# A change to a kernel

A Trainium2 kernel in Tile. Each change is traced through the code before it is run; then its result is given, and at the end why.

## The inputs

From the reference program:

~~~python
D_MODEL = 1024
BATCH = 1
SEQ = 1024
DEPTH = 1
HEAD_DIM = 64
D_MIX = D_MODEL
DIFF_HEADS = (3 * D_MIX) // (8 * HEAD_DIM)
DIFF_DV = HEAD_DIM
DIFF_DK = HEAD_DIM // 2
DSA_HEADS = (3 * D_MIX) // (8 * HEAD_DIM)
DSA_DH = HEAD_DIM
DSA_LATENT = 2 * HEAD_DIM
N_IDX_HEADS = 8
D_IDX = 64
DSA_TOPK_MAX = 256
RET_HEADS = D_MIX // HEAD_DIM - DIFF_HEADS - DSA_HEADS
RET_DK = HEAD_DIM
RET_DV = HEAD_DIM
RET_CHUNK = 128
Q_BLOCK = 128
ROPE_BASE = 10000.0
NORM_EPS = 1e-6
NEG = -1e30
IDX_SCALE = (N_IDX_HEADS ** -0.5) * (D_IDX ** -0.5)
IN_SIZES = (
    DIFF_HEADS * 2 * DIFF_DK,
    DIFF_HEADS * 2 * DIFF_DK,
    DIFF_HEADS * DIFF_DV,
    DSA_HEADS * DSA_DH,
    DSA_LATENT,
    N_IDX_HEADS * D_IDX,
    D_IDX,
    N_IDX_HEADS,
    RET_HEADS * RET_DK,
    RET_HEADS * RET_DK,
    RET_HEADS * RET_DV,
    D_MIX,
)
IN_COLS = sum(IN_SIZES)
kernel_name = "hymba_style_diff_dsa_retention_trunk"
_drawn_inputs = setup_inputs
def setup_inputs(seed: int = 0) -> dict:
    key = jax.random.key(seed)
    ks = jax.random.split(key, 11)
    f32 = jnp.float32
    x = jax.random.normal(ks[0], (BATCH, SEQ, D_MODEL), f32)
    attn_norm = 1.0 + 0.02 * jax.random.normal(ks[1], (DEPTH, D_MODEL), f32)
    w_in = jax.random.normal(ks[2], (DEPTH, D_MODEL, IN_COLS), f32) * D_MODEL ** -0.5
    diff_lambda = 0.1 * jax.random.normal(ks[3], (DEPTH, 4, DIFF_DK), f32)
    diff_norm = 1.0 + 0.02 * jax.random.normal(ks[4], (DEPTH, DIFF_DV), f32)
    kv_norm = 1.0 + 0.02 * jax.random.normal(ks[5], (DEPTH, DSA_LATENT), f32)
    w_uk = jax.random.normal(ks[6], (DEPTH, DSA_HEADS, DSA_DH, DSA_LATENT), f32) * DSA_LATENT ** -0.5
    w_uv = jax.random.normal(ks[7], (DEPTH, DSA_HEADS, DSA_LATENT, DSA_DH), f32) * DSA_LATENT ** -0.5
    ret_norm = 1.0 + 0.02 * jax.random.normal(ks[8], (DEPTH, RET_DV), f32)
    w_out = jax.random.normal(ks[9], (DEPTH, D_MIX, D_MODEL), f32) * (D_MIX ** -0.5) * (2 * DEPTH) ** -0.5
    final_norm = 1.0 + 0.02 * jax.random.normal(ks[10], (D_MODEL,), f32)
    return {"x": x, "attn_norm": attn_norm, "w_in": w_in, "diff_lambda": diff_lambda,
            "diff_norm": diff_norm, "kv_norm": kv_norm, "w_uk": w_uk, "w_uv": w_uv,
            "ret_norm": ret_norm, "w_out": w_out, "final_norm": final_norm}
def setup_inputs(seed=0):
    import zlib
    import numpy as np
    out = dict(_drawn_inputs(seed))
    spreads = {}
    factors = {'attn_norm': 4.254,
     'diff_lambda': 3.831,
     'diff_norm': 8.0,
     'kv_norm': 8.0,
     'ret_norm': 8.0,
     'final_norm': 2.922}
    for name, (base, spread) in spreads.items():
        noise = np.random.default_rng([zlib.crc32(name.encode()), seed]).standard_normal(out[name].shape)
        drawn = base * np.exp(spread * noise) if base else spread * noise
        out[name] = __import__('jax').numpy.asarray(drawn.astype(out[name].dtype))
    for name, factor in factors.items():
        out[name] = (out[name] * factor).astype(out[name].dtype)
    return out
~~~

## The kernel

This version passes the check below.

~~~python
import math
from contextlib import ExitStack
import numpy as np
import concourse.bass as bass
import concourse.tile as tile
from concourse import mybir
from concourse.masks import make_identity
F = mybir.dt.float32
FR = mybir.dt.float32r
BF = mybir.dt.bfloat16
I32 = mybir.dt.int32
AF = mybir.ActivationFunctionType
OP = mybir.AluOpType
PSUM = bass.MemoryType.PSUM
S = 1024
D = 1024
NB = 8
KC = 8
TOPK = 256
NEG = -1e30
EPS = 1e-6
LAM_INIT = 0.8 - 0.6 * math.exp(-0.3 * 0)
IDX_SCALE = (8 ** -0.5) * (64 ** -0.5)
C_DQ, C_DK, C_DV, C_SQ, C_CKV, C_IQ, C_IK, C_RQ, C_RK, C_RV, C_G = (
    0, 384, 768, 1152, 1536, 1664, 2176, 2248, 2504, 2760, 3016)
WA = 384 + 72
C_R = (C_RQ, C_RK, C_RV)
K = {'mk': 'up ky', 'mp': 's2 g5 g4', 'rt': ('hl', 'pq'), 's0': ('gg', 'gg', 'ag', 'gg', 'vg', 'gg', 'vg', 'vg'), 'xp': 2, 'bufs': (8, 3, 3, 5, 3, 4, 1), 'pp': (7,), 'rot': 0, 'order': 'g0 g1 k1 q1 k2', 'order2': 'q2 g2 rq g6 s0 ck g7 s1 M g3 rv rk | ', 'wd': 36, 'wt': 13, 'wg': 119, 'gw': 56, 'rw': 26, 'rx': 132, 'pw': 40, 'ow': 84, 'nf': 2, 'ev': 200, 'late': 8, 'de': ('aa', 'aa', 'aa'), 'da': 'ax', 'gd': (7, 4, 2), 'hlp': 'sqkk', 'tkp': '', 'vt': 'v', 'rs': 'x', 'nv': 1, 'dn': 'v', 'ws': 'gg', 'oe': ('av', 'gg'), 'one': 0, 'idx': (42, 40), 'iqs': 'iq2 iq3 q0 k0'}
NST, NP, NPQ, NW, NHL, NHALF, NY = K["bufs"]
def _tables():
    inv = (np.float32(10000.0) ** (-np.arange(32, dtype=np.float32) / np.float32(32))).astype(np.float32)
    ang = (np.arange(S, dtype=np.float32)[:, None] * inv[None, :]).astype(np.float32)
    trig = np.concatenate([np.cos(ang.astype(np.float64)), np.sin(ang.astype(np.float64))], 1)
    lg = np.log(1.0 - 2.0 ** (-5.0 - np.arange(4.0)))
    p = np.arange(S, dtype=np.float64)[:, None] + 1.0
    decay = np.concatenate([np.exp(p * lg), np.exp(-p * lg) * 64 ** -0.5], 1)
    return trig.astype(np.float32), decay.astype(np.float32)
def mix(*streams):
    live = [[g, float(total), 0.0] for g, total in streams]
    while live:
        s = min(live, key=lambda v: v[2] / v[1])
        try:
            c = next(s[0])
            s[2] += c
            yield c
        except StopIteration:
            live.remove(s)
def interleave(*streams):
    for _ in mix(*streams):
        pass
def drain(*gens):
    for g in gens:
        for _ in g:
            pass
class Trunk:
    def __init__(self, ctx, tc, ins, out):
        self.tc, self.nc = tc, tc.nc
        self.i, self.out = ins, out
        self.sb = ctx.enter_context(tc.tile_pool(name="sb", bufs=1))
        self.ps = ctx.enter_context(tc.tile_pool(name="ps", bufs=1, space=PSUM))
        self.dr = ctx.enter_context(tc.tile_pool(name="dr", bufs=1, space=bass.MemoryType.DRAM))
        self.n = 0
        self.late = []
        self.qd, self.gd, self.rt = {}, {}, {}
        self.yo = {c: self.dram(f"yo{c}", [128, S]) for c in (0, 1, 2)}
        self.gr = self.dram("gr", [2, 128, S])
        self.gd[6], self.gd[7] = self.gr[0], self.gr[1]
        self.yd = [self.dram(f"yd{j}", [8, 128, 512]) for j in range(2)]
    def name(self, base):
        self.n += 1
        return f"{base}{self.n}"
    def slot(self, base, shape, dt=F):
        return self.sb.tile(shape, dt, name=self.name(base), tag="st", bufs=NST)
    def ptile(self, n):
        return self.sb.tile([128, n], F, name=self.name("pp"), tag="p", bufs=NP)
    def half(self, base, shape=(128, 512), dt=F):
        return self.sb.tile(list(shape), dt, name=self.name(base), tag="h", bufs=NHALF)
    def dram(self, base, shape, dt=F):
        return self.dr.tile(shape, dt, name=base, tag=base)
    def const(self, base, shape, dt=F):
        return self.sb.tile(shape, dt, name=base, tag=base)
    def pS(self):
        return self.ps.tile([128, 1024], F, name=self.name("pS"), tag="S", bufs=2)
    def pB(self, shape=(128, 512)):
        return self.ps.tile(list(shape), F, name=self.name("pB"), tag="B", bufs=2)
    def pG(self, shape=(128, 512)):
        return self.ps.tile(list(shape), F, name=self.name("pG"), tag="G", bufs=2)
    def cp(self, eng, out, in_):
        if eng == "a":
            self.nc.scalar.activation(out, in_, AF.Copy)
        elif eng == "x":
            self.nc.any.tensor_copy(out=out, in_=in_)
        elif eng == "v":
            self.nc.vector.tensor_copy(out, in_)
        else:
            self.nc.gpsimd.tensor_scalar(out, in_, 1.0, 0.0, op0=OP.mult, op1=OP.add)
    def split(self, hi, lo, src, e1="a", e2="v"):
        self.cp(e1, hi, src)
        (self.nc.vector if e2 == "v" else self.nc.gpsimd).tensor_tensor(lo, src, hi.bitcast(F), OP.subtract)
    def mv(self, out, in_):
        self.nc.sync.dma_start(out.bitcast(F), in_.bitcast(F))
    def mm3(self, ps, wh, wl, xh, xl, start, stop):
        mm = self.nc.tensor.matmul
        mm(ps, wh, xh, start=start, stop=False)
        mm(ps, wh, xl, start=False, stop=False)
        mm(ps, wl, xh, start=False, stop=stop)
    def setup(self):
        nc, i = self.nc, self.i
        nc.scalar.preload_act_table_set("natural_log_exp_and_others")
        self.ident = self.const("ident", [128, 128])
        make_identity(nc, self.ident)
        self.gb = self.ptile(1024)
        nc.scalar.dma_start(self.gb, bass.AP(tensor=i["attn_norm"].tensor, offset=i["attn_norm"].offset,
                                             ap=[[0, 128], [1, 1024]]))
        self.x = {}
        for b in range(NB):
            self.x[b] = self.slot("x", [128, 1024])
            nc.sync.dma_start(self.x[b], i["x"][0, b * 128:(b + 1) * 128, :])
            if b == K["xp"] - 1:
                self.wide()
        self.uh = self.sb.tile([128, KC, S], FR, name="uh", tag="uh")
        self.ul = self.sb.tile([128, KC, S], FR, name="ul", tag="ul")
        self.cb = self.const("cb", [128, 1024], BF)
        nc.gpsimd.memset(self.cb, 0.0)
        nc.gpsimd.affine_select(out=self.cb[:, 896:], in_=self.cb[:, 896:], compare_op=OP.is_ge, fill=NEG,
                                base=0, pattern=[[-1, 128]], channel_multiplier=1)
        self.ct = self.const("ct", [128, 128])
        nc.vector.memset(self.ct, 1.0)
        self.bd = self.const("bd", [128, 128])
        nc.vector.memset(self.bd, 0.0)
        for a in range(2):
            nc.vector.memset(self.bd[a * 64:(a + 1) * 64, a * 64:(a + 1) * 64], 1.0)
    def setup_late(self):
        nc, i = self.nc, self.i
        def ld(out, in_):
            self.tc.keep_in_program_order(nc.sync.dma_start(out, in_))
        self.g2 = {}
        for key in ("diff_norm", "ret_norm"):
            t = self.const("c_" + key, [128, 1])
            for a in range(2):
                ld(t[a * 64:(a + 1) * 64, :], i[key].rearrange("o p -> p o"))
            self.g2[key] = t
        nc.vector.tensor_scalar(self.g2["diff_norm"], self.g2["diff_norm"], 1.0 - LAM_INIT, None, op0=OP.mult)
        self.kvg = self.const("kvg", [128, 1])
        ld(self.kvg, i["kv_norm"].rearrange("o p -> p o"))
        dl = self.half("dl", [128, 4, 32])
        ld(dl, bass.AP(tensor=i["diff_lambda"].tensor, offset=i["diff_lambda"].offset,
                       ap=[[0, 128], [32, 4], [1, 32]]))
        pr = self.half("pr", [128, 2, 32])
        nc.vector.tensor_tensor(pr, dl[:, 0:4:2, :], dl[:, 1:4:2, :], OP.mult)
        e = self.const("lam2", [128, 2])
        nc.vector.tensor_reduce(e, pr, axis=mybir.AxisListType.X, op=OP.add)
        nc.scalar.activation(e, e, AF.Exp)
        self.nlam = self.const("nlam", [128, 1])
        nc.vector.tensor_tensor(self.nlam, e[:, 1:2], e[:, 0:1], OP.subtract)
        nc.vector.tensor_scalar(self.nlam, self.nlam, -LAM_INIT, None, op0=OP.add)
        m1 = self.sb.tile([128, NB, 72], F, name="trigdec", tag="m1")
        self.trig, self.dec = m1[:, :, 0:64], m1[:, :, 64:72]
        ld(self.trig, i["trig"].rearrange("(b p) c -> p b c", p=128))
        ld(self.dec, i["decay"].rearrange("(b p) c -> p b c", p=128))
    def rstd_small(self, ss, n, tag):
        nc = self.nc
        w = ss.shape[1]
        t = self.sb.tile([128, 3, w], F, name=self.name("rs"), tag=tag, bufs=2)
        v, r, q = (t[:, j] for j in range(3))
        nc.vector.tensor_scalar(v, ss, 1.0 / n, EPS, op0=OP.mult, op1=OP.add)
        nc.scalar.activation(r, v, AF.Ln)
        nc.scalar.activation(r, r, AF.Exp, scale=-0.5)
        nc.vector.scalar_tensor_tensor(q, r, v, r, op0=OP.mult, op1=OP.mult)
        nc.vector.tensor_scalar(q, q, -0.5, 1.5, op0=OP.mult, op1=OP.add)
        nc.vector.tensor_tensor(r, r, q, OP.mult)
        return r
    def prep_a(self, b):
        nc = self.nc
        xt = self.x[b]
        junk = self.half("junk", [128, 1024], BF)
        ss = self.sb.tile([128, 1], F, name=self.name("ss"), tag="ss", bufs=2)
        nc.scalar.activation(junk, xt, AF.Square, accum_out=ss)
        r = self.rstd_small(ss, D, "rs1")
        nc.vector.scalar_tensor_tensor(xt, xt, r, self.gb, op0=OP.mult, op1=OP.mult)
    def prep_b(self, b):
        nc = self.nc
        xt = self.x.pop(b)
        p = self.pS()
        for k in range(KC):
            nc.tensor.transpose(p[:, k * 128:(k + 1) * 128], xt[:, k * 128:(k + 1) * 128], self.ident)
        pv = p.rearrange("p (k s) -> p k s", k=KC)
        sl = slice(b * 128, (b + 1) * 128)
        self.split(self.uh[:, :, sl], self.ul[:, :, sl], pv)
    def wtile(self, base, shape, dt=FR):
        return self.sb.tile([128] + shape, dt, name=self.name(base), tag="w", bufs=NW)
    def rtile(self, shape):
        return self.sb.tile([128] + shape, F, name=self.name("wr"), tag="wr", bufs=2)
    def wide(self):
        raws = []
        for k0 in range(0, KC, 2):
            tag, bufs = ("pq", NPQ) if k0 < 2 * NPQ else ("hl", NHL)
            raw = self.sb.tile([128, 2, WA], F, name=self.name("wr"), tag=tag, bufs=bufs)
            for a, b, c in ((0, 384, C_DV), (384, WA, C_IK)):
                self.nc.sync.dma_start(raw[:, :, a:b], self.i["w_in"][
                    0, k0 * 128:(k0 + 2) * 128, c:c + b - a].rearrange("(k p) c -> p k c", p=128))
            raws.append(raw)
        self.dvw = raws
    def wsplit(self, c0, w):
        hs, ls = [], []
        if w == WA:
            big = [self.sb.tile([128, 4, w], FR, name=self.name("wb"), tag="pt", bufs=2) for _ in range(2)]
            big += [self.sb.tile([128, 2, w], FR, name=self.name("wb"), tag="hl", bufs=NHL) for _ in range(2)]
            big += [self.wtile("wb", [2, w]) for _ in range(2)]
            hs = [big[k // 4][:, k % 4] for k in range(KC)]
            ls = [big[2 + k // 2][:, k % 2] for k in range(KC)]
            for k in range(KC):
                self.split(hs[k], ls[k], self.dvw[k // 2][:, k % 2], *K["s0"][k])
            return hs, ls
        n = 1024 // w
        for k0 in range(0, KC, n):
            h, l = (self.wtile("w" + x, [n, w]) for x in "hl")
            for j in range(0, n, n // 2):
                raw = self.rtile([n // 2, w])
                self.nc.sync.dma_start(raw, self.i["w_in"][0, (k0 + j) * 128:(k0 + j + n // 2) * 128,
                                                           c0:c0 + w].rearrange("(k p) c -> p k c", p=128))
                self.split(h[:, j:j + n // 2], l[:, j:j + n // 2], raw, *K["ws"])
            hs += [h[:, j] for j in range(n)]
            ls += [l[:, j] for j in range(n)]
        return hs, ls
    def evict(self, evac, *args):
        with self.tc.high_priority(offset=K["ev"]):
            evac(*args)
    def gemm(self, unit):
        kind, c0, width, evac = unit
        hs, ls = self.wsplit(c0, width)
        mm = self.nc.tensor.matmul
        for j in range(2 if kind == "b" else NB):
            n = 512 if kind == "b" else 128
            ps = self.pG((128, 512 if kind == "b" else width))
            sl = slice(j * n, (j + 1) * n)
            for k in range(KC):
                uh, ul = self.uh[:, k, sl], self.ul[:, k, sl]
                if kind == "b":
                    self.mm3(ps, hs[k], ls[k], uh, ul, k == 0, k == KC - 1)
                else:
                    mm(ps, uh, hs[k], start=k == 0, stop=False)
                    mm(ps, uh, ls[k], start=False, stop=False)
                    mm(ps, ul, hs[k], start=False, stop=k == KC - 1)
                if k == KC - 1:
                    self.evict(evac, j, ps)
                yield 0.64 if kind == "b" else 0.32 * width / 256
    def to_dram(self, key, n=2):
        r = 128 // n
        d = self.qd[key] = self.dram("q" + key, [n, 2, r, S])
        def evac(half, ps):
            sl = slice(half * 512, half * 512 + 512)
            t = self.sb.tile([128, 2, 512], FR, name=self.name("hl"), tag="hl", bufs=NHL)
            if key[:2] in K["hlp"]:
                nc = self.nc
                f, lo, hi = t[:, 1].bitcast(F), t[:, 1], t[:, 0]
                nc.scalar.activation(f, ps, AF.Copy)
                self.cp("g", hi, f)
                nc.gpsimd.tensor_tensor(lo, f, hi.bitcast(F), OP.subtract)
            else:
                self.split(t[:, 0], t[:, 1], ps)
            for g in range(n):
                self.nc.sync.dma_start(d[g][:, :, sl].rearrange("c p s -> p c s"), t[g * r:(g + 1) * r].bitcast(F))
        return evac
    def stack(self, key, g, order, c0=0, c1=S, q=None):
        n, _, r, _ = self.qd[key].shape
        if q is None:
            q = self.slot("st", [128, S], FR)
        d = self.qd[key][g]
        o = 0
        while o < len(order):
            two = order[o:o + 2] == "hl"
            src = d.rearrange("c p s -> (c p) s") if two else d["hl".index(order[o])]
            w = 2 if two else 1
            self.nc.sync.dma_start(q[o * r:(o + w) * r, c0:c1].bitcast(F), src[:, c0:c1])
            o += w
        return q
    def idx_scores(self, t):
        nc = self.nc
        if t == 0:
            self.sc, self.sct = {}, {}
            for grp in ((7,), (6,), (5,), (4, 2), (3,)):
                n = sum(128 * (b + 1) for b in grp)
                t_ = self.slot("sc", [128, 1024]) if grp != (3,) else self.const("sc3", [128, 512])
                self.sct[grp[0]] = t_
                o = 0
                for b in grp:
                    self.sc[b] = t_[:, o:o + 128 * (b + 1)]
                    o += 128 * (b + 1)
        for a in range(2):
            h = 2 * t + a
            q2 = self.stack(f"iq{t}", a, "hl")
            for b in range(NB - 1, 1, -1):
                n = 128 * (b + 1)
                p = self.pS()
                for c in range(0, n, 512):
                    e = min(n, c + 512)
                    qb = q2[:, b * 128:(b + 1) * 128]
                    nc.tensor.matmul(p[:, c:e], qb, self.kkh[:, c:e], start=True, stop=False)
                    nc.tensor.matmul(p[:, c:e], qb, self.kkl[:, c:e], start=False, stop=True)
                rel = self.ptile(n)
                nc.scalar.activation(rel, p[:, :n], AF.Relu)
                acc, iw = self.sc[b], self.iw[:, b, h:h + 1]
                if h == 0:
                    nc.vector.tensor_scalar(acc, rel, iw, None, op0=OP.mult)
                else:
                    nc.vector.scalar_tensor_tensor(acc, rel, iw, acc, op0=OP.mult, op1=OP.add)
                if h == 7:
                    nc.vector.tensor_tensor(acc[:, n - 128:], acc[:, n - 128:], self.cb[:, 896:], OP.add)
                yield n / 1024 * 1.2
    def topk(self):
        nc = self.nc
        gd = K["gd"]
        ga = tuple(b for b in range(7, 1, -1) if b not in gd)
        nv = {b: 128 * (b + 1) for b in range(2, NB)}
        sc = self.sc
        jv = self.sb.tile([128, 1024], BF, name="jv", tag="jv", bufs=1)
        ja = self.const("ja", [128, 1024], mybir.dt.int8)
        hb = self.sb.tile([128, 1024], BF, name="hb", tag="hb", bufs=1)
        nc.gpsimd.tensor_scalar(hb, sc[7].bitcast(BF)[:, 1::2], 1.0, 0.0, op0=OP.mult, op1=OP.add)
        cols = {b: j for j, b in enumerate(gd + ga)}
        nd_, nc_ = len(gd), len(cols)
        thr = self.const("thr", [128, nc_])
        for b, j in cols.items():
            nc.vector.memset(thr[:, j:j + 1], nv[b] - TOPK + 0.5 if b in gd else float(nv[b] - 2 * TOPK + 1))
        c = self.const("tk_c", [128, nc_], I32)
        m = self.const("tk_m", [128, nc_], I32)
        cnt = self.const("tk_n", [128, nc_])
        def count(b, t, op, bit=0):
            j = cols[b]
            nc.vector.tensor_scalar(jv[:, :nv[b]], hb if b == 7 and bit >= 16 else sc[b], t, 0.0, op0=op, op1=OP.add,
                                    accum_out=cnt[:, j:j + 1])
        def cut(b):
            return c[:, cols[b]:cols[b] + 1].bitcast(F)
        for b in gd + ga:
            count(b, 0.0, OP.is_ge)
            yield 0.8
        nc.vector.tensor_scalar(m, cnt, float(TOPK), -1.0, op0=OP.is_lt, op1=OP.mult)
        nc.vector.tensor_scalar(c, m, 1 << 30, None, op0=OP.bitwise_xor)
        for bit in range(30, -1, -1):
            nxt = (1 << bit) >> 1
            for b in ga:
                nc.scalar.activation(ja[:, :nv[b]], sc[b], AF.Sign, bias=cut(b), scale=-1.0,
                                     accum_out=cnt[:, cols[b]:cols[b] + 1])
            yield 0.8
            for b in gd:
                count(b, cut(b), OP.is_lt, bit)
            nc.vector.tensor_tensor(cnt, cnt, thr, OP.is_gt)
            nc.vector.tensor_scalar(m, cnt, float(1 << bit), float(nxt), op0=OP.mult, op1=OP.add)
            nc.vector.tensor_tensor(c, m, c, OP.bitwise_xor)
            yield 1.6
        w = self.const("tk_w", [128, 2, len(ga)])
        for b in ga:
            count(b, cut(b), OP.is_gt)
        cf = c[:, nd_:].bitcast(F)
        nc.vector.scalar_tensor_tensor(w[:, 0], cf, -1.0, cf, op0=OP.mult, op1=OP.max)
        nc.vector.tensor_scalar(w[:, 1], cnt[:, nd_:], float(TOPK), 2.0 ** -24 * (1 + 2.0 ** -10), op0=OP.is_ge,
                                op1=OP.mult)
        nc.vector.tensor_tensor(w[:, 0], w[:, 0], w[:, 1], OP.mult)
        nc.vector.tensor_tensor(cf, cf, w[:, 0], OP.add)
        yield 2.4
        A, C, T3 = (self.sct[b].bitcast(BF) for b in (7, 5, 3))
        self.bias = {0: self.cb[:, 896:], 1: self.cb[:, 768:], 7: A[:, :1024], 6: A[:, 1024:1920], 5: C[:, :768],
                     4: C[:, 768:1408], 3: T3[:, :512], 2: T3[:, 512:896]}
        self.cut = cut
    def ties(self, blocks):
        nc = self.nc
        for b in blocks:
            n, T = 128 * (b + 1), self.cut(b)
            sg = self.sb.tile([128, 1024], BF, name=self.name("sg"), tag="jv", bufs=1)[:, :n]
            eq = self.sb.tile([128, 1024], BF, name=self.name("eq"), tag="hb", bufs=1)[:, :n]
            pre = self.sc[b]
            nd = self.sb.tile([128, 1], F, name=self.name("nd"), tag="nd", bufs=2)
            nc.scalar.activation(sg, pre, AF.Sign, bias=T, scale=-1.0, accum_out=nd)
            nc.vector.tensor_scalar(eq, sg, 0.0, 1.0, op0=OP.is_equal, op1=OP.mult)
            nc.vector.tensor_tensor_scan(pre, eq, eq, 0.0, OP.add, OP.bypass)
            nc.vector.tensor_scalar(nd, nd, pre[:, n - 1:n], 0.5, op0=OP.add, op1=OP.mult)
            nc.vector.tensor_scalar(nd, nd, TOPK - n / 2.0, None, op0=OP.add)
            nc.vector.scalar_tensor_tensor(eq, pre, nd, sg, op0=OP.is_gt, op1=OP.add)
            nc.vector.tensor_scalar(self.bias[b], eq, 0.5, NEG, op0=OP.is_gt, op1=OP.mult)
            yield n / 1024 * 5
    def pair(self, tag, bufs):
        t = self.sb.tile([128, 2, 512], F, name=self.name(tag), tag=tag, bufs=bufs)
        return t[:, 0], t[:, 1]
    def rms_cs(self, y, tmp, p, gain, ones):
        nc = self.nc
        sq, v, r = tmp
        nc.scalar.activation(sq, y, AF.Square)
        nc.tensor.matmul(p, ones, sq, start=True, stop=True)
        nc.vector.tensor_scalar(v, p, 1.0 / (64 if ones is self.bd else 128), EPS, op0=OP.mult, op1=OP.add)
        nc.scalar.activation(r, v, AF.Ln)
        nc.scalar.activation(r, r, AF.Exp, scale=-0.5)
        nc.gpsimd.tensor_tensor(sq, r, r, OP.mult)
        nc.gpsimd.tensor_tensor(sq, sq, v, OP.mult)
        nc.gpsimd.tensor_scalar(sq, sq, -0.5, 1.5, op0=OP.mult, op1=OP.add)
        nc.vector.scalar_tensor_tensor(y, y, gain, r, op0=OP.mult, op1=OP.mult)
        nc.vector.tensor_tensor(y, y, sq, OP.mult)
    def raw_store(self, c, a, g, o):
        t = self.sb.tile([128, 128], F, name=self.name("yo"), tag="yo", bufs=NY)
        self.cp(K["rs"], t, o)
        for u in range(2):
            q = (2 * g + u) * 128
            self.nc.sync.dma_start(self.yo[c][a * 64:(a + 1) * 64, q:q + 128], t[u * 64:(u + 1) * 64])
    def finish(self, c, half, gain, bufs, p):
        nc = self.nc
        y, g, v, r = bufs
        hs = slice(half * 512, half * 512 + 512)
        nc.sync.dma_start(y, self.yo[c][:, hs])
        self.rms_cs(y, (g, v, r), p, self.g2[gain], self.bd)
        nc.sync.dma_start(v, self.gd[c][:, hs])
        nc.gpsimd.tensor_tensor(y, y, v, OP.mult)
        nc.sync.dma_start(self.yd[half][c], y)
    def ret_evac(self, key):
        nc = self.nc
        x = "qkv".index(key)
        if not hasattr(self, "rd"):
            self.rd = self.dram("rd", [128, NB, 3, 256])
        def evac(b, ps):
            t = self.sb.tile([128, 1024], F, name=self.name("rt"), tag="hl", bufs=NHL)
            dst = t[:, 512:768]
            if key == "v":
                nc.scalar.activation(dst, ps, AF.Copy)
            else:
                t12 = t[:, 0:512].rearrange("p (x h a c) -> p x h a c", x=2, h=4, a=2)
                t1, t2 = t12[:, 0], t12[:, 1]
                eng = nc.vector
                eng = nc.vector
                if K["rot"]:
                    nc.scalar.activation(t[:, 768:1024], ps, AF.Copy)
                    ps, eng = t[:, 768:1024], nc.gpsimd
                pv = ps.rearrange("p (h a c) -> p h a c", h=4, a=2)
                cs = self.trig[:, b, 0:32][:, None, None, :].to_broadcast([128, 4, 2, 32])
                sn = self.trig[:, b, 32:64][:, None, None, :].to_broadcast([128, 4, 2, 32])
                eng.tensor_tensor(t1, pv, cs, OP.mult)
                eng.tensor_tensor(t2, pv, sn, OP.mult)
                dv = dst.rearrange("p (h a c) -> p h a c", h=4, a=2)
                nc.gpsimd.tensor_tensor(dv[:, :, 0], t1[:, :, 0], t2[:, :, 1], OP.subtract)
                nc.gpsimd.tensor_tensor(dv[:, :, 1], t2[:, :, 0], t1[:, :, 1], OP.add)
                sc = self.dec[:, b, 4 * x:4 * x + 4][:, :, None].to_broadcast([128, 4, 64])
                d3 = dst.rearrange("p (h c) -> p h c", h=4)
                nc.gpsimd.tensor_tensor(d3, d3, sc, OP.mult)
            nc.sync.dma_start(self.rd[:, b, x], dst)
        return evac
    def retention(self, half):
        nc = self.nc
        if not half:
            nc.gpsimd.affine_select(out=self.ct, in_=self.ct, compare_op=OP.is_ge, fill=0.0,
                                    base=0, pattern=[[1, 128]], channel_multiplier=-1)
            self.rst = self.sb.tile([128, 2, 128], F, name="rst", tag="rst")
        st = self.rst
        def rt(tag):
            return self.sb.tile([128, 1024], F, name=self.name("rt"), tag=tag, bufs=NPQ if tag == "pq" else NHL)
        for b in range(half * 4, half * 4 + 4):
            A, Bt = (rt(t) for t in K["rt"])
            nc.sync.dma_start(A[:, 0:768].rearrange("p (x c) -> p x c", x=3), self.rd[:, b])
            q, k, v = (A[:, x * 256:(x + 1) * 256] for x in range(3))
            kv = A[:, 768:1024].rearrange("p (a s) -> p a s", a=2)
            qkt = Bt[:, 0:512].rearrange("p (a s) -> p a s", a=4)
            at = Bt[:, 512:1024].rearrange("p (c a s) -> p c a s", c=2, a=2)
            p = self.pG((128, 4, 128))
            for a in range(2):
                nc.tensor.transpose(p[:, a], q[:, a * 128:(a + 1) * 128], self.ident)
                nc.tensor.transpose(p[:, 2 + a], k[:, a * 128:(a + 1) * 128], self.ident)
            nc.scalar.activation(qkt, p, AF.Copy)
            nc.sync.dma_start(A[:, 0:256].rearrange("p (c s) -> p c s", c=2),
                              self.gr[:, :, b * 128:(b + 1) * 128].rearrange("c p s -> p c s"))
            yield 1.0
            pa = [self.pG((128, 4, 128)) for _ in range(2)]
            for h in range(4):
                r = slice(64 * (h % 2), 64 * (h % 2) + 64)
                nc.tensor.matmul(pa[h % 2][:, h // 2], qkt[r, 2 + h // 2], qkt[r, h // 2], start=True, stop=True)
            for c in range(2):
                nc.vector.tensor_tensor(at[:, c], pa[c][:, 0:2], self.ct[:, None, :].to_broadcast([128, 2, 128]),
                                        OP.mult)
            if b < NB - 1:
                for a in range(2):
                    nc.tensor.matmul(pa[0][:, 2 + a], k[:, a * 128:(a + 1) * 128], v[:, a * 128:(a + 1) * 128],
                                     start=True, stop=True)
                nc.vector.tensor_tensor(kv, pa[0][:, 2:4], self.bd[:, None, :].to_broadcast([128, 2, 128]), OP.mult)
            yield 1.0
            po = self.pG((128, 2, 128))
            for a in range(2):
                for c in range(2):
                    h = 2 * a + c
                    nc.tensor.matmul(po[c * 64:(c + 1) * 64, a], v[:, h * 64:(h + 1) * 64], at[:, c, a],
                                     start=True, stop=not b)
                if b:
                    nc.tensor.matmul(po[:, a], st[:, a], qkt[:, a], start=False, stop=True)
            y, sq, v, r = (Bt[:, 256 * j:256 * j + 256] for j in range(4))
            nc.scalar.activation(y.rearrange("p (a s) -> p a s", a=2), po, AF.Copy)
            if b == 0:
                nc.gpsimd.tensor_copy(st, kv)
            elif b < NB - 1:
                nc.gpsimd.tensor_tensor(st, st, kv, OP.add)
            yield 1.0
            self.rms_cs(y, (sq, v, r), self.pG((128, 256)), self.g2["ret_norm"], self.bd)
            nc.gpsimd.tensor_tensor(y, y, A[:, 0:256], OP.mult)
            o = b % 4 * 128
            nc.sync.dma_start(self.yd[half][6:8, :, o:o + 128].rearrange("c p s -> p c s"),
                              y.rearrange("p (c s) -> p c s", c=2))
            yield 1.0
    def dv_evac(self):
        nc = self.nc
        self.v = self.sb.tile([128, NB, 384], F, name=self.name("v"), tag="v")
        self.iw = self.const("iw", [128, NB, 8])
        self.kkh, self.kkl = self.slot("kkh", [128, S], FR), self.slot("kkl", [128, S], FR)
        kt = self.half("kt", [128, NB, 64])
        def evac(b, ps):
            nc.scalar.activation(self.v[:, b, :], ps[:, 0:384], AF.Copy)
            nc.scalar.activation(kt[:, b], ps[:, 384:448], AF.Copy)
            nc.vector.tensor_scalar(self.iw[:, b], ps[:, 448:456], IDX_SCALE, None, op0=OP.mult)
            if b % 4 == 3:
                sl = slice(b * 128 - 384, b * 128 + 128)
                p = self.pB()
                for j in range(4):
                    nc.tensor.transpose(p[0:64, j * 128:(j + 1) * 128], kt[:, b - 3 + j], self.ident)
                self.split(self.kkh[0:64, sl], self.kkl[0:64, sl], p[0:64])
            if b == NB - 1:
                self.mv(self.kkh[64:128], self.kkh[0:64])
                self.mv(self.kkl[64:128], self.kkl[0:64])
        return evac
    def attend(self, pair, stages, GB=2, groups=(3, 2, 1, 0)):
        nc = self.nc
        steps = [(a, g, i) for a in range(2) for g in groups
                 for i in range(g * GB, g * GB + GB)]
        head, scores, soft, comb = stages
        pts, val = {}, {}
        W = GB * 128
        N = len(steps)
        hd = {}
        for t in range(N + 2):
            if t < N:
                a, g, i = steps[t]
                if a not in hd:
                    hd[a] = head(a)
                val[t] = scores(hd[a], i)
            if t >= 2:
                a, g, i = steps[t - 2]
                pr = val.pop(t - 2)
                if (g, a) not in pts:
                    pts[g, a] = self.sb.tile([128, NB, W], F, name=self.name("pt"), tag="pt", bufs=2)
                pt = pts[g, a]
                qo = (i - g * GB) * 128
                for k0 in range(0, i + 1, 4):
                    nk = min(4, i + 1 - k0)
                    p = self.pB((128, 4, 128))
                    for k in range(nk):
                        nc.tensor.transpose(p[:, k], pr[:, (k0 + k) * 128:(k0 + k + 1) * 128], self.ident)
                    self.cp(self.evac_eng[k0 // 4], pt[:, k0:k0 + nk, qo:qo + 128], p[:, :nk])
            if 0 <= t - 1 < N:
                val[t - 1] = comb(val[t - 1])
            if t < N:
                val[t] = soft(steps[t][2], val[t])
            if t >= 2 and steps[t - 2][2] % GB == GB - 1:
                a, g, i = steps[t - 2]
                o = self.pB((128, 128))
                h = 2 * pair + a
                vals = [self.v[:, k, h * 64:(h + 1) * 64] for k in range(i + 1)]
                with self.tc.manual_schedule(engines={mybir.EngineType.PE}):
                    for k in (i, *range(i)):
                        for u in (1, 0):
                            if k < i or u:
                                self.last = nc.tensor.matmul(
                                    o[u * 64:(u + 1) * 64], vals[k], pts[g, a][:, k, u * 128:(u + 1) * 128],
                                    start=k == (i if u else 0), stop=k == i - 1, skip_group_check=True)
                yield 0.5, (a, g, o)
            yield (steps[min(t, N - 1)][2] + 1) / 4.5, None
    def diff(self, pair):
        nc = self.nc
        sc = 32 ** -0.5
        def head(a):
            return [(self.stack(f"dq{pair}", 2 * a + c, "hlhl"), self.stack(f"dk{pair}", 2 * a + c, "hllh"))
                    for c in range(2)]
        def scores(st, i):
            n = 128 * (i + 1)
            ps = []
            for c in range(2):
                sq, sk = st[c]
                if c == 0 or n > 512 or not K["one"]:
                    p = self.pS()
                elif c:
                    p = p[:, 512:]
                for c0 in range(0, n, 512):
                    e = min(n, c0 + 512)
                    nc.tensor.matmul(p[:, c0:e], sq[:, i * 128:(i + 1) * 128], sk[:, c0:e],
                                     start=True, stop=True)
                ps.append(p)
            return ps
        def soft(i, ps):
            n = 128 * (i + 1)
            P = []
            mx = self.sb.tile([128, 4], F, name=self.name("mx"), tag="mx", bufs=6)
            for c in range(2):
                t = self.ptile(n) if c else self.sb.tile([128, 1024], F, name=self.name("pq"), tag="pq", bufs=NPQ)[:, :n]
                nc.vector.tensor_tensor_reduce(t, ps[c][:, :n], self.cb[:, 1024 - n:], -sc, 3e38, OP.add, OP.min,
                                               mx[:, c:c + 1])
                nc.scalar.activation(t, t, AF.Exp, bias=mx[:, c:c + 1], scale=-1.0, accum_out=mx[:, 2 + c:3 + c])
                P.append(t)
            return P, mx
        def comb(v):
            P, mx = v
            if K["nv"] == 0:
                nc.vector.reciprocal(mx[:, 0:2], mx[:, 2:4])
                nc.vector.scalar_tensor_tensor(mx[:, 1:2], mx[:, 1:2], self.nlam, mx[:, 2:3], op0=OP.mult, op1=OP.mult)
                nc.vector.scalar_tensor_tensor(P[1], P[1], mx[:, 1:2], P[0], op0=OP.mult, op1=OP.add)
                nc.gpsimd.tensor_scalar(P[1], P[1], mx[:, 0:1], 1.0, op0=OP.mult, op1=OP.mult)
            else:
                nc.vector.reciprocal(mx[:, 2:3], mx[:, 2:3])
                nc.gpsimd.tensor_scalar(P[0], P[0], mx[:, 2:3], 1.0, op0=OP.mult, op1=OP.mult)
                nc.vector.reciprocal(mx[:, 3:4], mx[:, 3:4])
                nc.vector.tensor_scalar(mx[:, 3:4], mx[:, 3:4], self.nlam, None, op0=OP.mult)
                nc.vector.scalar_tensor_tensor(P[1], P[1], mx[:, 3:4], P[0], op0=OP.mult, op1=OP.add)
            return P[1]
        GB = 2
        self.evac_eng = K["de"][pair]
        for cost, ev in self.attend(pair, (head, scores, soft, comb), GB):
            if ev:
                a, g, o = ev
                self.raw_store(pair, a, g, o)
                if a == 1 and g % 2 == 0:
                    self.late.append([K["late"], pair, g // 2])
            self.tick()
            yield cost
    def tick(self, n=1):
        for e in self.late:
            e[0] -= n
        while self.late and self.late[0][0] <= 0:
            _, pair, half = self.late.pop(0)
            self.finish(pair, half, "diff_norm", [self.half("f") for _ in range(4)], self.pB())
    def dsa(self, pair, half):
        nc = self.nc
        def head(a):
            e = half * 512 + 512
            kk = [None, None]
            if not half:
                t = self.slot("st", [128, 2, 512], FR)
                kk = [t[:, j] for j in range(2)]
            return [self.stack(f"sq{pair}", a, "hl", e - 512, e)] + [self.stack(f"kk{pair}", a, o, 0, e, k)
                                                                     for o, k in zip(("hl", "lh"), kk)]
        def scores(st, i):
            q2, kh, kl = st
            n = 128 * (i + 1)
            p = self.pS()
            qb = q2[:, i * 128:(i + 1) * 128]
            for c0 in range(0, n, 512):
                e = min(n, c0 + 512)
                nc.tensor.matmul(p[:, c0:e], qb, kh[:, c0:e], start=True, stop=False)
                nc.tensor.matmul(p[:, c0:e], qb, kl[:, c0:e], start=False, stop=True)
            return p
        def soft(i, p):
            n = 128 * (i + 1)
            mx = self.sb.tile([128, 4], F, name=self.name("mx"), tag="mx", bufs=6)
            t = self.ptile(n)
            nc.vector.tensor_tensor_reduce(t, p[:, :n], self.bias[i], -0.125, 3e38, OP.add, OP.min, mx[:, 0:1])
            nc.scalar.activation(t, t, AF.Exp, bias=mx[:, 0:1], scale=-1.0, accum_out=mx[:, 1:2])
            return t, mx
        def comb(v):
            t, mx = v
            nc.vector.reciprocal(mx[:, 1:2], mx[:, 1:2])
            if K["dn"] == "v":
                nc.vector.tensor_scalar(t, t, mx[:, 1:2], None, op0=OP.mult)
            else:
                nc.gpsimd.tensor_scalar(t, t, mx[:, 1:2], 1.0, op0=OP.mult, op1=OP.mult)
            return t
        GB = 2
        gt = {}
        self.evac_eng = K["da"]
        for cost, ev in self.attend(pair, (head, scores, soft, comb), GB, (half * 2 + 1, half * 2)):
            if ev:
                a, g, o = ev
                r = slice(a * 64, (a + 1) * 64)
                def halves(d):
                    return d.rearrange("p (g u s) -> u p g s", g=2, u=2)
                if g % 2:
                    gt[a] = self.sb.tile([128, 2, 128], F, name=self.name("gt"), tag="h", bufs=NHALF)
                    src = halves(self.gd[3 + pair][r, half * 512:half * 512 + 512])
                    for u in range(2):
                        nc.sync.dma_start(gt[a][u * 64:(u + 1) * 64], src[u])
                y = gt[a][:, g % 2]
                nc.vector.tensor_tensor(y, o, y, OP.mult)
                if g % 2 == 0 or (half, pair) == (1, 2):
                    dst = halves(self.yd[half][3 + pair][r])
                    s = slice(g % 2, 1 + g % 2) if (half, pair) == (1, 2) else slice(0, 2)
                    for u in range(2):
                        nc.sync.dma_start(dst[u][:, s], gt[a][u * 64:(u + 1) * 64, s])
            self.tick()
            yield cost
    def ckv_evac(self):
        nc = self.nc
        self.ckh, self.ckl = (self.sb.tile([128, S], FR, name=self.name("ck"), tag="w", bufs=NW) for _ in range(2))
        def evac(half, ps):
            sl = slice(half * 512, half * 512 + 512)
            (ck, sq), (v, r) = self.pair("hl", NHL), self.pair("hl", NHL)
            nc.scalar.activation(ck, ps, AF.Copy)
            self.rms_cs(ck, (sq, v, r), self.pG(), self.kvg, self.ct)
            self.split(self.ckh[:, sl], self.ckl[:, sl], ck)
        return evac
    def kv_keys(self):
        nc, i = self.nc, self.i
        uk = self.wtile("uk", [2, 3, 128])
        raw = self.rtile([3, 128])
        nc.sync.dma_start(raw, i["w_uk_t"])
        self.split(uk[:, 0], uk[:, 1], raw, "g", "g")
        for pair in range(3):
            ev = self.to_dram(f"kk{pair}")
            for half in range(2):
                p = self.pG()
                sl = slice(half * 512, half * 512 + 512)
                self.mm3(p, uk[:, 0, pair], uk[:, 1, pair], self.ckh[:, sl], self.ckl[:, sl], True, True)
                ev(half, p)
                yield 0.7
    def kv_up(self):
        nc, i = self.nc, self.i
        uv = self.wtile("uv", [2, 384])
        raw = self.rtile([384])
        nc.sync.dma_start(raw, i["w_uv_t"])
        self.split(uv[:, 0], uv[:, 1], raw, "g", "g")
        d = self.vd = self.dram("vd", [128, NB, 384])
        for b in range(0, NB, 2):
            t = self.sb.tile([128, 2, 384], F, name=self.name("vt"), tag="hl", bufs=NHL)
            for j in range(2):
                sl = slice((b + j) * 128, (b + j + 1) * 128)
                p = self.pG((128, 384))
                self.mm3(p, self.ckh[:, sl], self.ckl[:, sl], uv[:, 0], uv[:, 1], True, True)
                self.cp(K["vt"][b // 2 % len(K["vt"])], t[:, j], p)
            nc.sync.dma_start(d[:, b:b + 2], t)
            yield 1.0
    def v_load(self):
        self.v = self.sb.tile([128, NB, 384], F, name=self.name("v"), tag="v")
        self.nc.sync.dma_start(self.v, self.vd)
    def gate_evac(self, c):
        nc = self.nc
        if c < 6:
            self.gd[c] = self.dram(f"gd{c}", [128, S])
        d = self.gd[c]
        def evac(half, ps):
            t = self.sb.tile([128, 2, 512], F, name=self.name("gt"), tag="hl", bufs=NHL)
            e, y = t[:, 0], t[:, 1]
            nc.scalar.activation(e, ps, AF.Exp, scale=-1.0)
            nc.scalar.activation(e, e, AF.Ln, bias=1.0)
            nc.scalar.activation(e, e, AF.Exp, scale=-1.0)
            nc.vector.tensor_tensor(y, ps, e, OP.mult)
            nc.sync.dma_start(d[:, half * 512:half * 512 + 512], y)
        return evac
    def run(self):
        nc = self.nc
        self.setup()
        def unit(t):
            x, n = t[0], t[1:]
            if t == "M":
                g = mix((units(K["mk"]), 8.2), (units(K["mp"]), 10.2 * len(K["mp"].split())))
            elif t == "ck":
                g = self.gemm(("b", C_CKV, 128, self.lazy2(self.ckv_evac)))
            elif t == "ky":
                g = self.kv_keys()
            elif t == "up":
                g = self.kv_up()
            elif t[:2] == "iq":
                g = self.gemm(("b", C_IQ + 128 * int(t[2]), 128, self.to_dram(t)))
            elif x == "r":
                g = self.gemm(("a", C_R["qkv".index(n)], 256, self.ret_evac(n)))
            elif x == "g":
                g = self.gemm(("b", C_G + 128 * int(n), 128, self.gate_evac(int(n))))
            else:
                c, key, m = {"q": (C_DQ, "dq", 4), "k": (C_DK, "dk", 4), "s": (C_SQ, "sq", 2)}[x]
                g = self.gemm(("b", c + 128 * int(n), 128, self.to_dram(key + n, m)))
            yield from g
        def seq(*gs):
            for g in gs:
                yield from g
        def units(s):
            return seq(*(unit(t) for t in s.split()))
        for b in range(NB):
            self.prep_a(b)
            self.prep_b(b)
        drain(self.gemm(("a", C_DV, WA, self.dv_evac())))
        with self.tc.manual_schedule(engines={mybir.EngineType.PE}):
            drain(units("iq0 iq1"))
            interleave((seq(*(self.idx_scores(t) for t in range(4))), K["idx"][0]), (units(K["iqs"]), K["idx"][1]))
        self.setup_late()
        interleave((seq(*(self.diff(p) for p in range(3))), K["wd"]),
                   (seq(self.topk(), self.ties((3, 2))), K["wt"]),
                   (units(K["order"] + " " + K["order2"].split("|")[0]), K["wg"]))
        self.v_load()
        interleave((seq(*(self.dsa(p, 0) for p in range(3))), 100), (self.ties((7, 6, 5, 4)), 110),
                   (seq(units(K["order2"].split("|")[1]), mix((self.retention(0), K["rw"]),
                                (seq(self.out_weights(), self.project(K["pp"], 0)), K["ow"]))), K["gw"]))
        interleave((seq(*(self.dsa(p, 1) for p in range(3))), 100),
                   (mix((self.retention(1), K["rx"]), (self.project(range(K["nf"])), 100)), K["pw"]))
        drain(self.project(range(K["nf"], 3)))
        with self.tc.issue_after(self.last.ins):
            drain(self.project([3]))
        drain(self.project(range(NB - 1, 3, -1)))
    def lazy2(self, make):
        b2 = {}
        def evac(half, ps):
            if half == 0:
                b2["e"] = make()
            b2["e"](half, ps)
        return evac
    def out_weights(self):
        nc, i = self.nc, self.i
        self.woh = self.sb.tile([128, KC, D], FR, name="woh", tag="uh")
        self.wol = self.sb.tile([128, KC, D], FR, name="wol", tag="ul")
        for k in range(KC):
            for c, e in zip((slice(0, 512), slice(512, D)), K["oe"]):
                raw = self.rtile([512])
                nc.sync.dma_start(raw, i["w_out"][0, k * 128:(k + 1) * 128, c])
                self.split(self.woh[:, k, c], self.wol[:, k, c], raw, *e)
            yield 1.0
    def project(self, blocks, part=None):
        nc, i = self.nc, self.i
        woh, wol = self.woh, self.wol
        wt = lambda n, dt=F: self.sb.tile([128, D], dt, name=self.name(n), tag="w", bufs=NW)
        mm = nc.tensor.matmul
        if not hasattr(self, "fn"):
            fn = self.fn = wt("fn")
            self.tc.keep_in_program_order(nc.sync.dma_start(fn, bass.AP(
                tensor=i["final_norm"].tensor, offset=i["final_norm"].offset, ap=[[0, 128], [1, 1024]])))
            self.xd = {}
        for b in blocks:
            sl = slice(b * 128, (b + 1) * 128)
            c0, c1 = (0, 3) if part == 0 else (3, 8) if b in self.xd else (0, 8)
            yr = self.sb.tile([128, c1 - c0, 128], FR, name=self.name("yr"), tag="w", bufs=NW)
            o = b % 4 * 128
            nc.sync.dma_start(yr.bitcast(F), self.yd[b // 4][c0:c1, :, o:o + 128].rearrange("c p s -> p c s"))
            xt = wt("xr")
            if b in self.xd:
                nc.sync.dma_start(xt, self.xd[b])
            else:
                self.tc.keep_in_program_order(nc.sync.dma_start(xt, i["x"][0, sl, :]))
            yh = self.sb.tile([128, c1 - c0, 128], FR, name=self.name("yh"), tag="hl", bufs=NHL)
            self.split(yh, yr, yr.bitcast(F))
            if part != 0:
                z = self.half("z", [128, D], BF)
                ss = self.sb.tile([128, 4], F, name=self.name("ss"), tag="sp", bufs=2)
            for dh in range(2):
                ds = slice(dh * 512, dh * 512 + 512)
                p = self.pG()
                for k in range(c0, c1):
                    mm(p, yh[:, k - c0], woh[:, k, ds], start=k == c0, stop=False)
                    mm(p, yh[:, k - c0], wol[:, k, ds], start=False, stop=False)
                    mm(p, yr[:, k - c0], woh[:, k, ds], start=False, stop=k == c1 - 1)
                    if k == c1 - 1:
                        nc.vector.tensor_tensor(xt[:, ds], p, xt[:, ds], OP.add)
                        if part != 0:
                            nc.scalar.activation(z[:, ds], xt[:, ds], AF.Square, accum_out=ss[:, dh:dh + 1])
                            if dh == 0:
                                nc.vector.tensor_tensor(xt[:, ds], xt[:, ds], self.fn[:, ds], OP.mult)
                    yield 0.64
            if part == 0:
                d = self.xd[b] = self.dram(f"xd{b}", [128, D])
                nc.sync.dma_start(d, xt)
                continue
            nc.vector.tensor_tensor(ss[:, 2:3], ss[:, 0:1], ss[:, 1:2], OP.add)
            r = self.rstd_small(ss[:, 2:3], D, "rs1")
            nc.scalar.activation(xt[:, :512], xt[:, :512], AF.Copy, scale=r)
            nc.scalar.dma_start(self.out[0, sl, :512], xt[:, :512])
            nc.vector.scalar_tensor_tensor(xt[:, 512:], xt[:, 512:], r, self.fn[:, 512:], op0=OP.mult, op1=OP.mult)
            nc.sync.dma_start(self.out[0, sl, 512:], xt[:, 512:])
_INS = ["x", "attn_norm", "w_in", "diff_lambda", "diff_norm", "kv_norm", "ret_norm", "w_out", "final_norm"]
def kernel(**inputs):
    import concourse.bacc as bacc
    from concourse.bass_utils import run_bass_kernel_spmd
    nc = bacc.Bacc("TRN2", target_bir_lowering=False, num_devices=1)
    host = {k: np.ascontiguousarray(inputs[k]) for k in _INS}
    uk = np.asarray(inputs["w_uk"])[0].transpose(2, 0, 1)
    host["w_uk_t"] = np.ascontiguousarray(uk.reshape(128, 3, 128))
    host["w_uv_t"] = np.ascontiguousarray(np.asarray(inputs["w_uv"])[0].transpose(1, 0, 2).reshape(128, 384))
    host["trig"], host["decay"] = _tables()
    arrays, ins = {}, {}
    for k, a in host.items():
        arrays[f"in_{k}_dram"] = a
        ins[k] = nc.dram_tensor(f"in_{k}_dram", a.shape, mybir.dt.from_np(a.dtype), kind="ExternalInput").ap()
    out = nc.dram_tensor("out_0_dram", (1, S, D), F, kind="ExternalOutput").ap()
    with tile.TileContext(nc, schedule_with_timeline_sim=True) as tc:
        with ExitStack() as ctx:
            Trunk(ctx, tc, ins, out).run()
    r = run_bass_kernel_spmd(nc, [arrays], core_ids=[0])
    return r.results[0]["out_0_dram"]
~~~

## The check

Each version is built for the chip and then run in the instruction-level simulator with its race detector on. The run must end, and the outputs must be finite and agree with the reference within bounds. A version can fail by a data race, a semaphore race, a deadlock, NaN or inf, wrong values, a read of memory that it has not written, or a refusal by the build. The simulator fills memory that was never written with NaN and refuses most reads of bytes that still belong to an earlier tile. Tile gives a tile its slot at its first write; tiles of one tag take their slots in the order in which the code first writes them, while other ready work may be reordered; a deadlock over slots is found when the kernel is built.

## Change 1, to the kernel above

~~~diff
--- before.py
+++ after.py
@@ -1,5 +1,6 @@
 import math
 from contextlib import ExitStack
+from itertools import islice
 import numpy as np
 import concourse.bass as bass
 import concourse.tile as tile
@@ -25,7 +26,7 @@
     0, 384, 768, 1152, 1536, 1664, 2176, 2248, 2504, 2760, 3016)
 WA = 384 + 72
 C_R = (C_RQ, C_RK, C_RV)
-K = {'mk': 'up ky', 'mp': 's2 g5 g4', 'rt': ('hl', 'pq'), 's0': ('gg', 'gg', 'ag', 'gg', 'vg', 'gg', 'vg', 'vg'), 'xp': 2, 'bufs': (8, 3, 3, 5, 3, 4, 1), 'pp': (7,), 'rot': 0, 'order': 'g0 g1 k1 q1 k2', 'order2': 'q2 g2 rq g6 s0 ck g7 s1 M g3 rv rk | ', 'wd': 36, 'wt': 13, 'wg': 119, 'gw': 56, 'rw': 26, 'rx': 132, 'pw': 40, 'ow': 84, 'nf': 2, 'ev': 200, 'late': 8, 'de': ('aa', 'aa', 'aa'), 'da': 'ax', 'gd': (7, 4, 2), 'hlp': 'sqkk', 'tkp': '', 'vt': 'v', 'rs': 'x', 'nv': 1, 'dn': 'v', 'ws': 'gg', 'oe': ('av', 'gg'), 'one': 0, 'idx': (42, 40), 'iqs': 'iq2 iq3 q0 k0'}
+K = {'mk': 'up ky', 'mp': 's2 g5 g4', 'rt': ('hl', 'pq'), 's0': ('gg', 'gg', 'ag', 'gg', 'vg', 'gg', 'vg', 'vg'), 'xp': 2, 'bufs': (8, 3, 3, 5, 3, 4, 1), 'pp': (7,), 'rot': 0, 'order': 'g0 g1 k1 q1 k2', 'order2': 'q2 g2 rq g6 s0 ck g7 s1 M g3 rv rk | ', 'wd': 36, 'wt': 13, 'wg': 119, 'gw': 56, 'rw': 26, 'rx': 132, 'pw': 40, 'ow': 84, 'nf': 2, 'ev': 200, 'late': 8, 'de': ('aa', 'aa', 'aa'), 'da': 'ax', 'gd': (7, 4, 2), 'hlp': 'sqkk', 'tkp': '', 'vt': 'v', 'rs': 'x', 'nv': 1, 'dn': 'v', 'ws': 'gg', 'oe': ('av', 'gg'), 'one': 0, 'idx': (42, 20), 'iqs': 'iq2 iq3', 'tk0': (18, 21)}
 NST, NP, NPQ, NW, NHL, NHALF, NY = K["bufs"]
 def _tables():
     inv = (np.float32(10000.0) ** (-np.arange(32, dtype=np.float32) / np.float32(32))).astype(np.float32)
@@ -778,8 +779,10 @@
             drain(units("iq0 iq1"))
             interleave((seq(*(self.idx_scores(t) for t in range(4))), K["idx"][0]), (units(K["iqs"]), K["idx"][1]))
         self.setup_late()
+        tk = seq(self.topk(), self.ties((3, 2)))
+        interleave((islice(tk, K["tk0"][0]), K["tk0"][1]), (units("q0 k0"), 21))
         interleave((seq(*(self.diff(p) for p in range(3))), K["wd"]),
-                   (seq(self.topk(), self.ties((3, 2))), K["wt"]),
+                   (tk, K["wt"]),
                    (units(K["order"] + " " + K["order2"].split("|")[0]), K["wg"]))
         self.v_load()
         interleave((seq(*(self.dsa(p, 0) for p in range(3))), 100), (self.ties((7, 6, 5, 4)), 110),
~~~

### Trace

1. The hunks, in order.
 - An import of `islice`.
 - In `K`, `'idx'` goes from `(42, 40)` to `(42, 20)`, `'iqs'` from `iq2 iq3 q0 k0` to `iq2 iq3`, and `'tk0': (18, 21)` is new. This touches DRAM tiles `qiq2`, `qiq3`, `qdq0`, `qdk0` and tags `w`, `wr`, `hl`, `G`.
 - In `run`, `tk` is a shared generator. 18 of its steps are interleaved with units `q0 k0`, then `tk` goes on beside `diff`. This touches `jv`, `hb`, `ja`, `thr`, `tk_*`.

2. The `islice` handling. `islice(tk, 18)` stops without taking a 19th item, so `tk` resumes intact. `topk` yields 6 times for the first counts, then twice per bit, so 18 steps end after bit 25 at cost 6*0.8 + 6*2.4 = 19.2. `mix` only calls `next`, which `islice` supports. No step is lost or doubled.

3. Do `q0` and `k0` exist before `diff(0)` stacks them? `interleave` runs until both streams end, and each unit is 16 yields of 0.64. Both halves of `dq0` and `dk0` are evacuated before the `diff` interleave begins. This closes on `interleave((islice(tk, ...)...), (units("q0 k0"), 21))` standing before it.

4. Does slot order change? Units still run iq0, iq1, iq2, iq3, q0, k0 on `w`, `wr`, `hl` and `G`. `setup_late` takes `h` tiles and constants only, and `topk` takes none of the unit tags. Leaving `manual_schedule` frees the PE order of q0 and k0, but their data and slot dependencies remain tracked. Nothing circular arises here.

5. Does each `iq` unit finish before `idx_scores` reads it? `mix` picks the stream with the smallest cost/total. The index stream costs 1.2*(8+7+6+5+4+3)/8 = 4.95 per head, over a total of 42. The unit stream costs 0.64 a call, now over 20, so 0.032 per call. `gemm` evacuates half 0 inside call 8 and half 1 inside call 16, before that call's yield.

6. First trips. Both fractions begin at 0. `idx_scores(0)` and `(1)` read `iq0` and `iq1`, drained earlier by `drain(units("iq0 iq1"))`. Unit call 1 runs `self.to_dram(t)`, so `self.qd["iq2"]` exists and there is no KeyError.

7. Middle trip, head 4. After four heads the index cost is 19.8, fraction 19.8/42 = 0.4714. The unit stream is called at 14*0.032 = 0.448 and moves to 15*0.032 = 0.480. Now 0.4714 is the minimum, so `idx_scores(2)` starts and runs `q2 = self.stack(f"iq{t}", a, "hl")`. Only 15 unit calls are done; call 16, which holds the half 1 evacuation, waits at 0.480. `stack` uses the defaults `c0=0, c1=S` and issues `dma_start(q[...][:, 0:1024], src[:, 0:1024])`. Columns 512:1024 of `qiq2` have no writer yet in the code's order. `bufs=1` DRAM tile `qiq2` has no other writer.

8. With the old numbers, call 16 was made at 9.6/40 = 0.24, well before 0.4714. The old total of 40 covered four units (40.96). The new 20 covers two (20.48), so each remaining unit is paced at half its former rate.

9. Head 6 is worse. `idx_scores(3)` starts at 29.7/42 = 0.7071. The unit stream has made 23 calls (22*0.032 = 0.704 was called, and 23 stands at 0.736). `iq3` began at call 17, so its half 0 evacuation is call 24 and half 1 is call 32. `stack("iq3", 0, "hl")` therefore reads a DRAM tile with no write at all before it.

10. Could the dependency tracking save it? It orders a read after writes already traced; a write traced later becomes a write-after-read, placed behind the read. So the later evacuation DMA cannot feed the earlier stack DMA. `manual_schedule` covers only the PE engine, and its order follows the code too. Nothing closes the suspicion.

11. Weighing. The islice split, the q0/k0 move and the slot order hold. The head 4 stack reads half of `qiq2` before it is written, on every schedule, since Python tracing fixes the order. Head 6 reads `qiq3` wholly unwritten. If execution went past it, NaN would enter the index scores, but the unwritten read comes first. A build-time complaint over the unwritten `qiq3` tile is the lesser alternative. The forecast is a read of memory never written.

Verdict before the run: it reads memory that it has not written, or goes out of bounds (chance of passing: 3 in 100).

### Result

The version produced NaN or inf.

~~~text
NonfiniteError: qiq2_720 has 65536 nan elements, 50%
~~~

## Trying a fix

Steps 7 and 8 found this. In the message, `qiq2_720` is the tile that step 7 names; head 4 reads one `d[g]` of 2*64*1024 = 131072 elements, and its unwritten columns 512:1024 are 2*64*512 = 65536, the 50%. The same total, 20 in `'idx': (42, 20)`, also causes step 9's late `iq3`.

~~~diff
--- before.py
+++ after.py
@@ -27,5 +27,5 @@
 WA = 384 + 72
 C_R = (C_RQ, C_RK, C_RV)
-K = {'mk': 'up ky', 'mp': 's2 g5 g4', 'rt': ('hl', 'pq'), 's0': ('gg', 'gg', 'ag', 'gg', 'vg', 'gg', 'vg', 'vg'), 'xp': 2, 'bufs': (8, 3, 3, 5, 3, 4, 1), 'pp': (7,), 'rot': 0, 'order': 'g0 g1 k1 q1 k2', 'order2': 'q2 g2 rq g6 s0 ck g7 s1 M g3 rv rk | ', 'wd': 36, 'wt': 13, 'wg': 119, 'gw': 56, 'rw': 26, 'rx': 132, 'pw': 40, 'ow': 84, 'nf': 2, 'ev': 200, 'late': 8, 'de': ('aa', 'aa', 'aa'), 'da': 'ax', 'gd': (7, 4, 2), 'hlp': 'sqkk', 'tkp': '', 'vt': 'v', 'rs': 'x', 'nv': 1, 'dn': 'v', 'ws': 'gg', 'oe': ('av', 'gg'), 'one': 0, 'idx': (42, 20), 'iqs': 'iq2 iq3', 'tk0': (18, 21)}
+K = {'mk': 'up ky', 'mp': 's2 g5 g4', 'rt': ('hl', 'pq'), 's0': ('gg', 'gg', 'ag', 'gg', 'vg', 'gg', 'vg', 'vg'), 'xp': 2, 'bufs': (8, 3, 3, 5, 3, 4, 1), 'pp': (7,), 'rot': 0, 'order': 'g0 g1 k1 q1 k2', 'order2': 'q2 g2 rq g6 s0 ck g7 s1 M g3 rv rk | ', 'wd': 36, 'wt': 13, 'wg': 119, 'gw': 56, 'rw': 26, 'rx': 132, 'pw': 40, 'ow': 84, 'nf': 2, 'ev': 200, 'late': 8, 'de': ('aa', 'aa', 'aa'), 'da': 'ax', 'gd': (7, 4, 2), 'hlp': 'sqkk', 'tkp': '', 'vt': 'v', 'rs': 'x', 'nv': 1, 'dn': 'v', 'ws': 'gg', 'oe': ('av', 'gg'), 'one': 0, 'idx': (42, 40), 'iqs': 'iq2 iq3', 'tk0': (18, 21)}
 NST, NP, NPQ, NW, NHL, NHALF, NY = K["bufs"]
 def _tables():
~~~

With total 40, call 16 is made at 9.6/40 = 0.24, before head 4 at 0.4714, and call 32 at 19.84/40 = 0.496, before head 6 at 0.7071. Both tiles are then whole before any stack reads them. No tile or byte is added, and `q0 k0` stay beside the first 18 top-k steps. The remaining risk is a wrong value in that moved overlap, which the first fault hid; the tags there are disjoint, so it weighs little. Chance of passing: 93 in 100.

The patched version passed the check.

The run bears out the mend of `'idx'` and the moved `q0 k0`; nothing was run on a chip. The patch cures the fault, since both stores of `iq2` and `iq3` are again traced before their loads. It gives up the change's pace of 20 and returns that entry to 40. By the arithmetic, a total above about 28.1 would also put call 32 before head 6, at less cost to the new pace.

## Why change 1 failed

The deciding rule is that Tile tracks dependencies in traced order, so a store traced later cannot feed a load traced earlier. Before the change, the pacing by the totals 42 and 40, with `iq2 iq3` first in `'iqs'`, kept the `iq2` and `iq3` stores ahead of their `stack` loads.

A chip would read stale DRAM and score heads with it, so harm follows from the code (not run).

The trace in hindsight. The forecast had the cause right but the kind of failure wrong: the verdict named a read of memory not written, and step 11 put that read ahead of any NaN, while the check ended with NaN or inf. Step 7 decided the cause. The run reports the unwritten bytes as NaN at the `qiq2` read.

Step 4 is false in "`setup_late` takes `h` tiles and constants only": it also takes `trigdec`, of tag `m1`, a tag from which no unit takes a tile.

Step 9's `iq3` fault follows from the same arithmetic, but the run stopped earlier. The patched version lacks it, with call 32 made at 0.496. The doubt in step 11 about a build complaint over `qiq3` is settled: the build let it through.

To carry over. When a change alters a pacing total or the unit list of a `mix`, recompute, for each consumer load, at which fraction the last store of the bytes that it reads is traced, and compare it with the fraction at which the load is traced.
